# A change to a kernel

A Trainium2 kernel in Tile. Each change is traced through the code before it is run; then its result is given, and at the end why.

## The inputs

From the reference program:

~~~python
D_MODEL = 1024
BATCH = 1
SEQ = 256
DEPTH = 1
ATTN_HEADS = 8
HEAD_DIM = 64
ATTN_W = ATTN_HEADS * HEAD_DIM
MOBA_BLOCK = 256
MOBA_TOPK = 3
Q_CHUNK = 64
POOL_GROUPS = 4
POOL_GROUP_W = 128
POOL_W = POOL_GROUPS * POOL_GROUP_W
POOL_WINDOWS = (2, 4, 8, 16)
NUM_BUCKETS = 32
MAX_DISTANCE = 128
D_FF = 2816
CONV_W = 3
EPS = 1e-6
IN_W = 3 * ATTN_W + POOL_W + 2 * D_MODEL
DEPTH_2 = 2
N_MIXERS = 2
A_Q_HEADS = D_MODEL // HEAD_DIM
A_KV_HEADS = A_Q_HEADS // 4
A_GROUP = A_Q_HEADS // A_KV_HEADS
WINDOW = 128
B_HEADS = D_MODEL // HEAD_DIM
BLOCK = 128
REL_BUCKETS = 32
REL_MAX_DIST = 128
FORGET_BIAS_INIT = 2.0
N_A_LAYERS = (DEPTH_2 + 1) // 2
N_B_LAYERS = DEPTH_2 // 2
A_IN = (A_Q_HEADS + 2 * A_KV_HEADS) * HEAD_DIM
B_IN = 3 * B_HEADS * HEAD_DIM + B_HEADS
_drawn_inputs = setup_inputs
def setup_inputs(seed=0):
    out = dict(first_inputs(seed))
    for name, value in second_inputs(seed + 1).items():
        if name != "x":
            out[name + "_2"] = value
    return out
def setup_inputs(seed=0):
    import zlib
    import numpy as np
    out = dict(_drawn_inputs(seed))
    spreads = {}
    factors = {'ada_b': 3.575,
     'norm1_g': 8.0,
     'q_norm_g': 8.0,
     'k_norm_g': 8.0,
     'rel_bias': 8.0,
     'pool_scale': 8.0,
     'w_branch_attn': 6.409,
     'norm2_g': 8.0,
     'conv_b': 8.0,
     'norm_g_2': 7.436,
     'swa_q_g_2': 8.0,
     'swa_k_g_2': 8.0,
     'swa_sink_2': 64.0,
     'fox_b_f_2': 28.769,
     'fox_q_g_2': 8.0,
     'fox_k_g_2': 8.0}
    for name, (base, spread) in spreads.items():
        noise = np.random.default_rng([zlib.crc32(name.encode()), seed]).standard_normal(out[name].shape)
        drawn = base * np.exp(spread * noise) if base else spread * noise
        out[name] = __import__('jax').numpy.asarray(drawn.astype(out[name].dtype))
    for name, factor in factors.items():
        out[name] = (out[name] * factor).astype(out[name].dtype)
    return out
~~~

## The kernel

This version passes the check below. Parts that the changes do not touch are left out, as marked.

~~~python
from collections import deque
from contextlib import ExitStack
import numpy as np
import concourse.bass as bass
from concourse import mybir
F32 = mybir.dt.float32
F32R = mybir.dt.float32r
AF = mybir.ActivationFunctionType
ALU = mybir.AluOpType
AX = mybir.AxisListType
P = 128
S = 256
D = 1024
KT = 8
DFF = 2816
FT = 22
EPS = 1e-6
NEG = -1e30
RING = 5
UNITS = 6
POOL_WINDOWS = (2, 4, 8, 16)
_SM = [
    ("c", 8), ("c2", 8), ("adab", 48), ("adab2", 144), ("n1g", 8), ("n2g", 8), ("ng2", 48),
# ... lines 24 to 26 left out
_CS = [("ident", 128), ("flip", 128), ("tri", 256), ("mask", 256), ("inv", 64)]
_OH = 766
def _cols(spec):
    at, out = 0, {}
    for n, w in spec:
        out[n] = (at, at + w)
        at += w
    return out, at
SMC, NSM = _cols(_SM)
CSC, NCS = _cols(_CS)
class K:
    def __init__(self, ctx, tc, a, out):
        self.tc, self.nc, self.a, self.out = tc, tc.nc, a, out
        ctx.enter_context(tc.manual_schedule())
        PS = bass.MemoryType.PSUM
        ep = lambda name, bufs=1, **k: ctx.enter_context(tc.tile_pool(name=name, bufs=bufs, **k))
# ... lines 43 to 55 left out
        self.n_unit = 0
        self.used = 0
        self.ready = deque()
        self.side = deque()
        self.aux = []
        self.deferred = []
        self.credit = 0.0
        self.rate = 1.0
        self.pair = {}
        self.mods = {}
    def add_w(self, src, cols, cuts):
        self.items.append(dict(kind="w", src=src, cols=cols, cuts=cuts))
    def add_ada(self, pair, k, mode):
        self.items.append(dict(kind="ada", src=self.a["ada1" if pair < 3 else "ada2"][pair if pair < 3 else pair - 3, k],
                               cols=2048, pair=pair, k=k, mode=mode))
    def pump(self):
        while self.n_dma < len(self.items) and (self.n_dma < RING or self.items[self.n_dma - RING].get("done")):
            it = self.items[self.n_dma]
            if self.n_dma in self.hooks:
                self.hooks.pop(self.n_dma)()
            t = self.wr.tile([P, 2048], F32, name=f"w{self.n_dma}", tag="w")
            self.nc.sync.dma_start(t[:, : it["cols"]], it["src"])
            it["tile"] = t
            self.n_dma += 1
    def prep_one(self, fill=False):
        if self.n_prep >= len(self.items):
            return False
        self.pump()
        it = self.items[self.n_prep]
        if "tile" not in it:
            return False
        if it["kind"] == "ada":
            if it["mode"] == "pe" and not fill:
                return False
            self.ada(it)
            it["done"] = True
            self.n_prep += 1
            self.pump()
            return True
        if self.n_unit >= self.used + UNITS:
            return False
        j = it.setdefault("at", 0)
        lo_c, hi_c = it["cuts"][j], it["cuts"][j + 1]
        n = hi_c - lo_c
        hi = self.sp.tile([P, 1024], F32R, name=f"h{self.n_unit}", tag="uh")
        lo = self.sp.tile([P, 1024], F32R, name=f"l{self.n_unit}", tag="ul")
        src = it["tile"][:, lo_c:hi_c]
        self.nc.scalar.copy(hi[:, :n], src)
        self.nc.vector.tensor_tensor(lo[:, :n], src, hi[:, :n].bitcast(F32), op=ALU.subtract)
        self.ready.append((hi, lo, n))
        self.n_unit += 1
        it["at"] = j + 1
        if j + 2 == len(it["cuts"]):
            it["done"] = True
            self.n_prep += 1
        self.pump()
        return True
    def prep(self, n=1):
        while n and self.prep_one():
            n -= 1
    def unit(self):
        while not self.ready:
            assert self.prep_one(True), "the stream stands still"
        return self.ready.popleft()
    def tick(self):
        self.aux_step()
        self.prep_one()
        self.credit = self.credit + self.rate if self.side else 0.0
        while self.credit >= 1:
            self.credit -= 1
            self.side_step()
    def side_step(self):
        while self.side:
            try:
                next(self.side[0])
                return True
            except StopIteration:
                self.side.popleft()
        return False
    def aux_step(self):
        for g in list(self.aux):
            if next(g, self) is self:
                self.aux.remove(g)
    def flush_side(self):
        while self.aux or self.side:
            self.aux_step()
            self.side_step()
    def soon(self, g):
        if next(g, self) is not self:
            self.aux.append(g)
    def run_deferred(self):
        for f in self.deferred:
            f()
        self.deferred = []
    def sm(self, name, j=0, w=1):
        lo = SMC[name][0] + j
        return self.smt[:, lo : lo + w]
    def cs(self, name, lo=0, hi=None):
        b, e = CSC[name]
        return self.cst[:, b + lo : e if hi is None else b + hi]
    def ptile(self, tag, bufs=1, cols=512, name=None):
        return self.ps.tile([P, cols], F32, name=name or tag, tag=tag, bufs=bufs)
    def mm(self):
        t = self.ps.tile([P, 2, 512], F32, name="mm", tag="mm", bufs=2)[:, :, :S]
        return t, [t[:, 0], t[:, 1]]
    def wtile(self, shape, tag, bufs, dt=F32):
        return self.wk.tile(shape, dt, name=tag, tag=tag, bufs=bufs)
    def split(self, hi, lo, src):
        self.nc.scalar.copy(hi, src)
        self.soon(self.low(hi, lo, src))
    def low(self, hi, lo, src):
        yield
        self.nc.vector.tensor_tensor(lo, src, hi.bitcast(F32), op=ALU.subtract)
    def ada(self, it):
        nc, p, k = self.nc, it["pair"], it["k"]
        st = self.pair.setdefault(p, dict(acc=False, pe=None, part=False, n=0))
        w = it["tile"]
        block2 = p >= 3
        if it["mode"] == "pe":
            if st["pe"] is None:
                st["pe"] = self.ptile("O")
                st["first"] = True
            rep = self.crep[1 if block2 else 0]
            for g in range(4):
                nc.tensor.matmul(st["pe"][32 * g : 32 * g + 32, :], rep[:, k, :], w[:, g * 512 : g * 512 + 512],
                                 start=st["first"], stop=it["last"], skip_group_check=True)
            st["first"] = False
            if it["last"]:
                if k == 7 and not st["acc"] and not st["part"]:
                    pass
                else:
                    if st["part"]:
                        nc.vector.tensor_tensor(self.modacc, st["pe"], self.modacc, op=ALU.add)
                    else:
                        nc.vector.tensor_copy(self.modacc, st["pe"])
                    st["part"] = True
                    st["pe"] = None
        else:
            c = self.cact[:, (8 if block2 else 0) + k : (8 if block2 else 0) + k + 1]
            if st["acc"]:
                nc.vector.scalar_tensor_tensor(self.acc, w, c, self.acc, op0=ALU.mult, op1=ALU.add)
            else:
                nc.vector.tensor_scalar(self.acc, w, c, None, op0=ALU.mult)
            st["acc"] = True
        st["n"] += 1
        if st["n"] == 8:
            if it["mode"] == "pe":
                self.ada_done(p)
            else:
                self.deferred.append(lambda: self.ada_done(p))
    def ada_done(self, p):
# ... lines 207 to 219 left out
        mod = self.cp.tile([P, 16], F32, name=f"mod{p}", tag=f"mod{p}")
        bias = self.sm("adab", p * 16, 16) if p < 3 else self.sm("adab2", (p - 3) * 16, 16)
        nc.vector.tensor_tensor(mod, tr.rearrange("p (b j) -> p b j", j=32)[:, :, 0], bias, op=ALU.add)
        for i in range(2):
# ... lines 224 to 236 left out
            if what == "a":
                g32 = self.cp.tile([P, 8], F32, name=f"g32{p}", tag=f"g32{p}{i}")
# ... lines 239 to 260 left out
    def warm(self):
        self.nc.scalar.activation(self.junk, self.ones[:, :1], AF.Abs_reciprocal_sqrt)
    def rstd(self):
        nc = self.nc
        eps = 1024 * EPS
        y = self.wtile([P, S], "ny", 1)
        nc.scalar.activation(y, self.ss[:, :S], AF.Abs_reciprocal_sqrt, bias=self.eps)
        t = self.wtile([P, S], "nu", 1)
        nc.vector.scalar_tensor_tensor(t, y, -0.5, y, op0=ALU.mult, op1=ALU.mult)
        nc.vector.scalar_tensor_tensor(t, self.ss[:, :S], eps, t, op0=ALU.add, op1=ALU.mult)
        nc.vector.scalar_tensor_tensor(y, t, 1.5, y, op0=ALU.add, op1=ALU.mult)
        return y
    def norm(self, key, y):
# ... lines 274 to 277 left out
        for n in range(KT + 1):
            if n < KT:
                t = self.wtile([P, S], "nt", 3)
                nc.vector.scalar_tensor_tensor(t, self.x[n], a[:, n : n + 1], y, op0=ALU.mult, op1=ALU.mult)
                hh = self.hp.tile([P, S], F32R, name=f"hh{n}", tag=f"hh{n}")
                nc.scalar.activation(hh, t, AF.Identity, bias=b[:, n : n + 1])
                ts.append((t, hh))
            if n:
                t, hh = ts[n - 1]
                hl = self.hp.tile([P, S], F32R, name=f"hl{n - 1}", tag=f"hl{n - 1}")
                nc.vector.scalar_tensor_tensor(hl, t, b[:, n - 1 : n], hh.bitcast(F32), op0=ALU.add, op1=ALU.subtract)
                self.h.append((hh, hl))
    def ws(self, outs, xs, start=True, stop=True, wide=256, unit=None):
        hi, lo, n = unit or self.unit()
        rows = n // wide
        assert rows == len(xs)
        for r in range(rows):
            xh, xl = xs[r]
            for j, o in enumerate(outs):
                c = r * wide + j * P
                a, z = start and r == 0, stop and r == rows - 1
                self.nc.tensor.matmul(o, hi[:, c : c + P], xh, start=a, stop=False)
                self.nc.tensor.matmul(o, hi[:, c : c + P], xl, start=False, stop=False)
                self.nc.tensor.matmul(o, lo[:, c : c + P], xh, start=False, stop=z)
            if r == rows - 1:
                self.used += 1
            self.tick()
    def xs(self, outs, xs, start=True, stop=True):
        hi, lo, n = self.unit()
        rows = n // 256
        for r in range(rows):
            xh, xl = xs[r]
            wh, wl = hi[:, r * 256 : r * 256 + 256], lo[:, r * 256 : r * 256 + 256]
            for j, o in enumerate(outs):
                t = slice(j * P, j * P + P)
                a, z = start and r == 0, stop and r == rows - 1
                self.nc.tensor.matmul(o, xh[:, t], wh, start=a, stop=False)
                self.nc.tensor.matmul(o, xh[:, t], wl, start=False, stop=False)
                self.nc.tensor.matmul(o, xl[:, t], wh, start=False, stop=z)
            if r == rows - 1:
                self.used += 1
            self.tick()
    def proj(self, how):
        self.run_deferred()
        both, outs = self.mm()
        how(outs, self.h[:4], stop=False)
        how(outs, self.h[4:], start=False)
        return both
    def ffn(self, gate, after, conv=False):
        nc = self.nc
        ar = [self.ar.tile([P, 8, 2, S], F32R, name=f"g{i}", tag=f"ar{i}") for i in range(3)]
        gh = lambda i: (ar[i // 8][:, i % 8, 0, :], ar[i // 8][:, i % 8, 1, :])
# ... lines 330 to 350 left out
        for j in range(4):
            _, outs = self.mm()
            us = [4, 4, 4, 4, 3, 3]
            at = 0
            for n, u in enumerate(us):
                if n % 2 == 0:
                    self.run_deferred()
                self.ws(outs, [gh(at + q) for q in range(u)], start=n == 0, stop=n == 5)
                at += u
            if j == 3:
                self.fill(2)
            self.resid(outs, j, gate)
            after(j)
    def resid(self, outs, j, gate):
        g = self.mods[gate]
        for i in range(2):
            n = 2 * j + i
            self.nc.vector.scalar_tensor_tensor(self.x[n], outs[i], g[:, n : n + 1], self.x[n], op0=ALU.mult, op1=ALU.add)
    def to_norm(self, key):
        def f(j):
            if j == 2:
                self.warm()
            self.square(2 * j)
            self.square(2 * j + 1)
            if j == 3:
                self.norm(key, self.rstd())
                self.fill(9)
        return f
    def to_out(self, j):
        for n in (2 * j, 2 * j + 1):
            self.nc.sync.dma_start(self.out[n * P : n * P + P, :], self.x[n])
    def fill(self, n=4):
        while n and self.n_prep < len(self.items) and self.items[self.n_prep]["kind"] == "ada" and self.items[self.n_prep]["mode"] == "pe":
            if not self.prep_one(True):
                break
            n -= 1
    def qk(self, both, dst, gains, then=None, by="ident"):
        nc = self.nc
        sq = self.wtile([P, 2, 256], "sq", 2)
        nc.scalar.activation(sq, both, AF.Square)
        r = self.wtile([P, 8], "r8", 2)
        nc.vector.tensor_reduce(r, sq.rearrange("p t (h d) -> p (t h) d", d=64), axis=AX.X, op=ALU.add)
        nc.vector.tensor_scalar(r, r, 64 * EPS, None, op0=ALU.add)
        nc.gpsimd.tensor_tensor(r, r, self.mhalf, op=ALU.pow)
        yield
        yield
        yield
        qn = self.wtile([P, 2, 256], "qn", 2)
        for t in range(2):
            nc.vector.tensor_tensor(qn[:, t].rearrange("p (h d) -> p h d", d=64), both[:, t].rearrange("p (h d) -> p h d", d=64),
                                    r[:, 4 * t : 4 * t + 4].unsqueeze(2).broadcast_to([P, 4, 64]), op=ALU.mult)
        yield
        yield
        ps = self.ptile("T")
        for j in range(2):
            for t in range(2):
                nc.tensor.transpose(ps[:, j * 256 + t * P : j * 256 + t * P + P], qn[:, t, j * P : j * P + P], self.cs(by))
        for d, g in zip(dst, gains):
            nc.scalar.activation(d, ps.rearrange("p (j s) -> p j s", j=2), AF.Identity, scale=g)
        if then is not None:
            then()
    def heads(self, pairs):
        prev = None
        for pr in pairs + [None]:
            if pr is not None:
                self.scores(pr)
                yield
            if prev is not None:
                for i in range(2):
                    self.turn(prev, i)
                    yield
                self.values(prev)
                yield
            prev = pr
    def scores(self, pr):
        nc = self.nc
        pr["s"] = []
        for i in range(2):
            ps = self.ptile("S", 2)
            nc.tensor.matmul(ps[:, 0:128], pr["qT"][:, 0:128], pr["kz"][i][:, 0:128], start=True, stop=True, skip_group_check=True)
            nc.tensor.matmul(ps[:, 128:384], pr["qT"][:, 128:256], pr["kz"][i], start=True, stop=True, skip_group_check=True)
            pr["s"].append(ps)
        pr["p"] = []
        for i in range(2):
            ps = pr["s"][i]
            b0, b1 = pr["bias"][i]()
            p = self.wtile([P, 384], "p", 4)
            st = self.wtile([P, 6], "st", 4)
            nm, den = st[:, 0:2], st[:, 2:4]
            sink = pr.get("sink")
            init = 3e38 if sink is None else self.nsink[:, sink[i] : sink[i] + 1]
            nc.vector.tensor_tensor_reduce(p[:, 0:128], ps[:, 0:128], b0, -1.0, init, ALU.add, ALU.min, nm[:, 0:1])
            nc.vector.tensor_tensor_reduce(p[:, 128:384], ps[:, 128:384], b1, -1.0, init, ALU.add, ALU.min, nm[:, 1:2])
            if sink is not None:
                nc.vector.tensor_scalar(st[:, 4:6], nm, self.sm("sink", sink[i]), None, op0=ALU.add)
                nc.scalar.activation(st[:, 4:6], st[:, 4:6], AF.Exp)
            nc.scalar.activation(p[:, 0:128], p[:, 0:128], AF.Exp, bias=nm[:, 0:1], scale=-1.0, accum_out=den[:, 0:1])
            nc.scalar.activation(p[:, 128:384], p[:, 128:384], AF.Exp, bias=nm[:, 1:2], scale=-1.0, accum_out=den[:, 1:2])
            pr["p"].append((p, st))
        for p, st in pr["p"]:
            den = st[:, 2:4]
            if pr.get("sink") is not None:
                nc.vector.tensor_tensor(den, den, st[:, 4:6], op=ALU.add)
            nc.vector.reciprocal(den, den)
            nc.vector.tensor_scalar(p[:, 0:128], p[:, 0:128], den[:, 0:1], None, op0=ALU.mult)
            nc.vector.tensor_scalar(p[:, 128:384], p[:, 128:384], den[:, 1:2], None, op0=ALU.mult)
    def turn(self, pr, i):
        nc = self.nc
        p = pr["p"][i][0]
        ps = self.ptile("T")
        for j in range(3):
            nc.tensor.transpose(ps[:, j * P : j * P + P], p[:, j * P : j * P + P], self.cs(pr["by"]))
        pt = self.wtile([P, 384], "pt", 2)
        nc.scalar.copy(pt, ps[:, :384])
        pr.setdefault("pt", []).append(pt)
    def values(self, pr):
        nc = self.nc
        o = self.ptile("O")
        for i in range(2):
            nc.tensor.matmul(o[64 * i : 64 * i + 64, 0:256], pr["v"][i][:, 0], pr["pt"][i][:, 0:256],
                             start=True, stop=False, skip_group_check=True)
        for i in range(2):
            nc.tensor.matmul(o[64 * i : 64 * i + 64, 128:256], pr["v"][i][:, 1], pr["pt"][i][:, 256:384],
                             start=False, stop=True, skip_group_check=True)
        self.split(*pr["dst"], o[:, :S])
    def toeplitz(self, rel, rows, oh, name):
        nc = self.nc
        h = rel.shape[-1]
        ps = self.ptile("T")
        nc.tensor.matmul(ps[:h, :383], rel[:33], oh[:33], start=True, stop=True)
        t = self.wtile([P, 384], "pt", 2)
        nc.vector.tensor_copy(t[:h, :383], ps[:h, :383])
        scr = self.dr.tile([h, 383], F32, name=name)
        nc.gpsimd.dma_start(scr, t[:h, :383])
        return scr
    def load_bias(self, dst, scr, h):
        s = scr[:]
        self.nc.gpsimd.dma_start(dst, bass.AP(tensor=s.tensor, offset=s.offset, ap=[[1, P], [383, h], [1, S]]))
    def setup(self):
        nc, a = self.nc, self.a
        cp = self.cp
        self.smt = cp.tile([P, NSM], F32, name="smt")
        nc.sync.dma_start(self.smt, a["small"])
        self.x = []
        xt = self.xp.tile([P, KT, S], F32, name="xt")
        nc.sync.dma_start(xt, a["x"])
        self.x = [xt[:, n, :] for n in range(KT)]
        self.cst = cp.tile([P, NCS], F32, name="cst")
        self.ones = cp.tile([P, P], F32, name="ones")
        nc.vector.memset(self.ones, 1.0)
        self.mhalf = cp.tile([P, 8], F32, name="mhalf")
        nc.vector.memset(self.mhalf, -0.5)
        self.eps = cp.tile([P, 1], F32, name="eps")
        nc.vector.memset(self.eps, 1024 * EPS)
        self.junk = cp.tile([P, 1], F32, name="junk")
        self.acc = cp.tile([P, 2048], F32, name="acc")
        self.modacc = cp.tile([P, 512], F32, name="modacc")
        self.cact = cp.tile([P, 16], F32, name="cact")
        nc.scalar.activation(self.cact, self.sm("c", 0, 16), AF.Silu)
        self.crep = []
        for i in range(2):
            t = cp.tile([P, 8, 32], F32, name=f"crep{i}")
            nc.vector.tensor_copy(t, self.cact[:, 8 * i : 8 * i + 8].unsqueeze(2).broadcast_to([P, 8, 32]))
            self.crep.append(t)
        self.nsink = cp.tile([P, 16], F32, name="nsink")
        nc.vector.tensor_scalar(self.nsink, self.sm("sink", 0, 16), -1.0, None, op0=ALU.mult)
        self.kg = {}
        for n in ("kg", "skg", "fkg"):
            t = cp.tile([P, 2], F32, name=f"{n}2")
# ... lines 520 to 524 left out
    def load_consts(self):
        nc = self.nc
        nc.sync.dma_start(self.cst, self.a["consts"])
        self.oh = self.ar.tile([P, _OH], F32, name="oh", tag="ar0")
        nc.sync.dma_start(self.oh[:33], self.a["onehot"])
    def biases(self):
        self.scr1 = self.toeplitz(self.sm("rb", 0, 8), 33, self.oh[:, 0:383], "scr1")
        self.scr2 = self.toeplitz(self.sm("rb2", 0, 16), 33, self.oh[:, 383:766], "scr2")
    def block1_mixer(self, key, gate, after):
        nc = self.nc
        ar1 = self.ar.tile([P, 16, S], F32R, name="b1b", tag="ar1")
        at = [(ar1[:, 2 * i], ar1[:, 2 * i + 1]) for i in range(4)]
        pl = [(ar1[:, 8 + 2 * i], ar1[:, 9 + 2 * i]) for i in range(4)]
        ar2 = self.ar.tile([P, 16, S], F32, name="b1c", tag="ar2")
        for g in range(2):
# ... lines 540 to 544 left out
            if g == 0:
                self.biases()
                ar0 = self.ar.tile([P, 16, S], F32, name="b1a", tag="ar0")
# ... lines 548 to 551 left out
            for j in range(2):
                hs = [4 * g + 2 * j + s for s in range(2)]
                pairs.append(dict(
                    qT=qT[:, j], kz=[kz[s][:, j] for s in range(2)],
                    v=[v[:, :, (2 * j + s) * 64 : (2 * j + s) * 64 + 64] for s in range(2)],
                    bias=[lambda h=h: (bt[:, h, 128:256], bt[:, h, 0:256]) for h in hs],
                    dst=at[2 * g + j], by="flip"))
            self.side.append(self.heads(pairs))
        ext = [self.wtile([P, 384], "d", 2)[:, : 16 + S] for i in range(2)]
        for e in ext:
            nc.vector.memset(e[:, :16], 0.0)
        for i in range(2):
            outs = self.proj(self.ws)
            self.soon(self.pool(outs, i, ext, pl))
        self.rate = 1.0
# ... lines 567 to 575 left out
        mt = self.ar.tile([P, 2, 8, S], F32R, name="b1m", tag="ar2")
        m = [(mt[:, 0, i], mt[:, 1, i]) for i in range(8)]
        for ch in range(2):
            for src, gt in ((at, sga), (pl, sgp)):
                for np_ in range(2):
                    self.run_deferred()
                    both, outs = self.mm()
                    self.ws(outs, src)
                    n = slice(ch * 4 + np_ * 2, ch * 4 + np_ * 2 + 2)
                    nc.vector.tensor_tensor(gt[:, n], both, gt[:, n], op=ALU.mult)
                    if gt is sgp:
                        nc.vector.tensor_tensor(sga[:, n], sga[:, n], sgp[:, n], op=ALU.add)
                        self.split(mt[:, 0, n], mt[:, 1, n], sga[:, n])
        self.mix_out(m, gate, after)
    def pool(self, outs, i, ext, pl):
        nc = self.nc
        for j in range(2):
            g = 2 * i + j
            w = POOL_WINDOWS[g]
            pt = self.wtile([P, S], "nt", 3)
            nc.scalar.copy(pt, outs[:, j])
            nc.scalar.copy(ext[0][:, 16:], outs[:, j])
            cur, d = 0, 1
            while d < w:
                nc.vector.tensor_tensor(ext[1 - cur][:, 16:], ext[cur][:, 16:], ext[cur][:, 16 - d : 16 - d + S], op=ALU.add)
                cur, d = 1 - cur, 2 * d
            e = ext[cur]
            z = self.wtile([P, S], "ny", 1)
            nc.vector.scalar_tensor_tensor(z, e[:, 16:], 1.0 / w, pt, op0=ALU.mult, op1=ALU.subtract)
            f = self.wtile([P, 16], "f16", 2)
            nc.vector.tensor_tensor(f, e[:, 16:32], self.cs("inv", 16 * g, 16 * g + 16), op=ALU.mult)
            nc.vector.tensor_tensor(z[:, :16], f, pt[:, :16], op=ALU.subtract)
            yield
            yield
            yield
            ps = self.ptile("T")
            nc.tensor.matmul(ps[:, :S], self.sm("poolw", 128 * g, 128), z, start=True, stop=True)
            t = self.wtile([P, S], "nu", 1)
            nc.scalar.activation(t, ps[:, :S], AF.Identity, scale=self.sm("psc", g))
            self.split(*pl[g], t)
            yield
    def tokens(self, v):
        self.nc.scalar.copy(v, self.proj(self.xs))
    def mix_out(self, at, gate, after):
        self.rate = 1.0
        self.run_deferred()
        us, outs = [], []
        for i in range(2):
            outs.append(self.mm()[1])
            us.append([self.unit() for _ in range(3)])
            self.ws(outs[i], at[:4], stop=False, unit=us[i][0])
            self.ws(outs[i], at[4:6], start=False, stop=False, unit=us[i][1])
        self.flush_side()
        for i in range(2):
            self.ws(outs[i], at[6:], start=False, unit=us[i][2])
            self.resid(outs[i], i, gate)
            after(i)
        for j in (2, 3):
            self.run_deferred()
            _, o = self.mm()
            self.ws(o, at[:4], stop=False)
            self.ws(o, at[4:6], start=False, stop=False)
            self.ws(o, at[6:], start=False)
            if j == 3:
                self.fill(2)
            self.resid(o, j, gate)
            after(j)
    def swa_mixer(self, gate, after):
        bt = self.ar.tile([P, 16, S], F32, name="swab", tag="ar0")
        self.load_bias(bt, self.scr2, 16)
        ar1 = self.ar.tile([P, 16, S], F32R, name="swaa", tag="ar1")
        at = [(ar1[:, 2 * i], ar1[:, 2 * i + 1]) for i in range(8)]
        ar2 = self.ar.tile([P, 16, S], F32, name="swac", tag="ar2")
        kz = [ar2[:, 2 * s : 2 * s + 2] for s in range(2)]
        v = ar2[:, 4:6]
        self.rate = 1.0
        self.soon(self.qk(self.proj(self.xs), kz, [self.kg["skg"][:, s : s + 1] for s in range(2)]))
        self.tokens(v)
        for i in range(4):
            qT = ar2[:, 6 + 2 * (i % 2) : 8 + 2 * (i % 2)]
            pairs = []
            for j in range(2):
                hs = [8 * (i // 2) + 4 * s + 2 * (i % 2) + j for s in range(2)]
                kv = [2 * (i // 2) + s for s in range(2)]
                pairs.append(dict(
                    qT=qT[:, j], kz=[kz[s][:, i // 2] for s in range(2)],
                    v=[v[:, :, u * 64 : u * 64 + 64] for u in kv],
                    bias=[lambda h=h: (bt[:, h, 128:256], bt[:, h, 0:256]) for h in hs],
                    sink=hs, dst=at[2 * i + j], by="flip"))
            self.soon(self.qk(self.proj(self.xs), [qT], [self.sm("sqg")], by="flip",
                              then=lambda pairs=pairs: self.side.append(self.heads(pairs))))
        self.mix_out(at, gate, after)
    def fox_gates(self, o, fb, fq):
        nc = self.nc
        x = self.wtile([P, S], "ny", 1)[:16]
        nc.scalar.activation(x, o[:16], AF.Identity, bias=self.sm("fb")[:16])
        e = self.wtile([P, S], "nu", 1)[:16]
        nc.vector.scalar_tensor_tensor(e, x, -1.0, x, op0=ALU.mult, op1=ALU.max)
        nc.scalar.activation(e, e, AF.Exp, scale=-1.0)
        nc.scalar.activation(e, e, AF.Ln, bias=self.ones[:16, :1])
        yield
        nc.vector.scalar_tensor_tensor(x, x, 0.0, e, op0=ALU.min, op1=ALU.subtract)
        yield
        ps = self.ptile("T")
        for t in range(2):
            nc.tensor.transpose(ps[:, 16 * t : 16 * t + 16], x[:, t * P : t * P + P], self.cs("ident", 0, 16)[:16])
        lf = self.wtile([P, 2, 16], "lf", 1)
        nc.vector.tensor_copy(lf, ps[:, :32].rearrange("p (t h) -> p t h", t=2))
        yield
        tri = self.cs("tri")
        ps = self.ptile("T")
        nc.tensor.matmul(ps[:16, :S], lf[:, 0], tri, start=True, stop=False, skip_group_check=True)
        nc.tensor.matmul(ps[:16, P:S], lf[:, 1], tri[:, :P], start=False, stop=True, skip_group_check=True)
        nf = self.wtile([P, S], "nt", 3)[:16]
        nc.vector.tensor_scalar(nf, ps[:16, :S], -1.0, None, op0=ALU.mult)
        scr = self.dr.tile([16, S], F32, name="scrf")
        nc.gpsimd.dma_start(scr, nf)
        s = scr[:]
        nc.gpsimd.dma_start(fb, bass.AP(tensor=s.tensor, offset=s.offset, ap=[[0, P], [S, 16], [1, S]]))
        yield
        ps = self.ptile("T")
        nc.tensor.matmul(ps[:, 0:16], tri[:, :P], lf[:, 0], start=True, stop=True, skip_group_check=True)
        nc.tensor.matmul(ps[:, 16:32], self.ones, lf[:, 0], start=True, stop=False, skip_group_check=True)
        nc.tensor.matmul(ps[:, 16:32], tri[:, :P], lf[:, 1], start=False, stop=True, skip_group_check=True)
        nc.vector.tensor_copy(fq, ps[:, :32].rearrange("p (t h) -> p t h", t=2))
    def fox_bias(self, h, fb, fq):
        nc = self.nc
        d = self.wtile([P, 384], "d", 2)
        mask = self.cs("mask")
        nc.vector.scalar_tensor_tensor(d[:, 0:128], fb[:, h, 0:128], fq[:, 0, h : h + 1], mask[:, 128:256], op0=ALU.add, op1=ALU.add)
        nc.vector.scalar_tensor_tensor(d[:, 128:384], fb[:, h], fq[:, 1, h : h + 1], mask, op0=ALU.add, op1=ALU.add)
        return d[:, 0:128], d[:, 128:384]
    def fox_mixer(self, gate, after):
        fb = self.ar.tile([P, 16, S], F32, name="foxb", tag="ar0")
        ar1 = self.ar.tile([P, 16, S], F32R, name="foxa", tag="ar1")
        at = [(ar1[:, 2 * i], ar1[:, 2 * i + 1]) for i in range(8)]
        ar2 = self.ar.tile([P, 16, S], F32, name="foxc", tag="ar2")
        fq = self.wtile([P, 2, 16], "fq", 1)
        self.run_deferred()
        o = self.mm()[1][0]
        self.ws([o], self.h, wide=P)
        self.soon(self.fox_gates(o, fb, fq))
        for g in range(4):
            b = 8 * (g % 2)
            qT, v = ar2[:, b : b + 2], ar2[:, b + 6 : b + 8]
            kz = [ar2[:, b + 2 + 2 * s : b + 4 + 2 * s] for s in range(2)]
            self.rate = 0.5
            self.soon(self.qk(self.proj(self.xs), [qT], [self.sm("fqg")]))
            self.soon(self.qk(self.proj(self.xs), kz, [self.kg["fkg"][:, s : s + 1] for s in range(2)]))
            self.tokens(v)
            pairs = []
            for j in range(2):
                hs = [4 * g + 2 * j + s for s in range(2)]
                pairs.append(dict(
                    qT=qT[:, j], kz=[kz[s][:, j] for s in range(2)],
                    v=[v[:, :, (2 * j + s) * 64 : (2 * j + s) * 64 + 64] for s in range(2)],
                    bias=[lambda h=h: self.fox_bias(h, fb, fq) for h in hs],
                    dst=at[2 * g + j], by="ident"))
            self.side.append(self.heads(pairs))
        self.mix_out(at, gate, after)
FULL = [0, 1024, 2048]
OUT = [0, 1024, 1536, 2048]
def stream(k, a):
    def up(t):
        return [(t[i], 2048, FULL) for i in range(FT)]
    def down(t):
        return [(t[j, :, lo * 256 : hi * 256], (hi - lo) * 256, [0, (hi - lo) * 128, (hi - lo) * 256])
                for j in range(4) for lo, hi in ((0, 8), (8, 16), (16, 22))]
    def whole(t, n, cuts=FULL):
        return [(t[i], cuts[-1], cuts) for i in range(n)]
    br = [(a[n][c], 2048, FULL) for c in range(2) for n in ("wba", "wbp")]
    phases = [
        (whole(a["w_in"], 16) + br + whole(a["w_out"], 4, OUT), 16, 23),
        (up(a["w_up"]) + down(a["w_down"]), 9, 20),
        (up(a["w13"][0]) + down(a["w2"][0]), 18, 31),
        (whole(a["swa_in"], 6) + whole(a["swa_out"], 4, OUT), 7, 7),
        (up(a["w13"][1]) + down(a["w2"][1]), 16, 25),
        (up(a["w13"][2]) + down(a["w2"][2]), 17, 33),
        ([(a["fox_f"], 1024, [0, 1024])] + whole(a["fox_in"], 12) + whole(a["fox_out"], 4, OUT), 5, 11),
        (up(a["w13"][3]) + down(a["w2"][3]), 0, 0),
    ]
    todo = deque((p, q) for p in range(1, 12) for q in range(8))
    for q in range(8):
        k.add_ada(0, q, "pe")
    for i, (ws, n, by) in enumerate(phases):
        cluster = 0 if i == 0 else min(5, n)
        first = 2 if i == 0 else 4
        rest = n - cluster
        at = {}
        for r in range(rest):
            c = first + int(r * (by - first) / rest)
            at[c] = at.get(c, 0) + 1
        for c, w in enumerate(ws):
            if c == 3:
                for _ in range(cluster):
                    k.add_ada(*todo.popleft(), "pe")
            for _ in range(at.get(c, 0)):
                k.add_ada(*todo.popleft(), "ve")
            k.add_w(*w)
    assert not todo
    its = k.items
    for i, it in enumerate(its):
        if it["kind"] == "ada":
            nx = its[i + 1] if i + 1 < len(its) else {}
            it["last"] = not (nx.get("kind") == "ada" and nx["mode"] == it["mode"] and nx["pair"] == it["pair"])
# ... lines 781 to 793 left out
        for _ in range(7):
# ... lines 795 to 821 left out
def _bucket(dist):
    n = np.maximum(dist, 0)
    nf = np.maximum(n, 1).astype(np.float32)
    large = 16 + (np.log(nf / np.float32(16)) / np.float32(np.log(8.0)) * np.float32(16)).astype(np.int32)
    return np.where(n < 16, n, np.minimum(large, 31))
def _lay(i):
    f = lambda n: np.asarray(i[n])
    vec = lambda v: v.reshape(-1, P).T
    rep = lambda v: np.tile(v.reshape(-1), 2).reshape(P, 1)
    def cols(w):
        r, n = w.shape
        return np.ascontiguousarray(w.reshape(r // P, P, n // 256, 256).transpose(2, 1, 0, 3)).reshape(n // 256, P, r * 2)
    def up(w):
        return np.ascontiguousarray(w.reshape(8, P, 2, FT, P).transpose(3, 1, 0, 2, 4)).reshape(FT, P, 2048)
    def branch(w):
        return np.ascontiguousarray(w.reshape(4, P, 2, 2, 256).transpose(2, 1, 3, 0, 4)).reshape(2, P, 2048)
    def ada(w):
        v = w.shape[1] // D
        return w.reshape(8, P, v // 2, 2, 8, 4, 32).transpose(2, 0, 1, 5, 3, 4, 6)
# ... lines 841 to 843 left out
    w = f("ada_w_2")
    a["ada2"] = np.ascontiguousarray(ada(np.concatenate([w[0], w[1]], axis=1))).reshape(9, 8, P, 2048)
    w = f("w_in")[0]
    order = [w[:, 512 * s + 256 * g : 512 * s + 256 * g + 256] for g in range(2) for s in range(3)]
    a["w_in"] = cols(np.concatenate(order + [w[:, 1536:]], axis=1))
    a["wba"], a["wbp"] = branch(f("w_branch_attn")[0]), branch(f("w_branch_pool")[0])
    a["w_out"] = cols(f("w_out")[0])
    a["w_up"], a["w_down"] = up(f("w_up")[0]), cols(f("w_down")[0])
    w = f("ffn_w13_2")
    a["w13"] = np.stack([up(w[l, j]) for l in range(2) for j in range(2)])
    w = f("ffn_w2_2")
    a["w2"] = np.stack([cols(w[l, j]) for l in range(2) for j in range(2)])
    heads = [8 * (q // 2) + 4 * s + 2 * (q % 2) + j for q in range(4) for j in range(2) for s in range(2)]
    w = f("swa_w_in_2")[0]
    q = w[:, :D].reshape(D, 16, 64)[:, heads].reshape(D, D)
    a["swa_in"] = cols(np.concatenate([w[:, D:], q], axis=1))
    a["swa_out"] = cols(f("swa_w_out_2")[0].reshape(16, 64, D)[heads].reshape(D, D))
    w = f("fox_w_in_2")[0]
    a["fox_f"] = np.zeros((P, 8, P), np.float32)
    a["fox_f"][:, :, :16] = w[:, 3 * D :].reshape(8, P, 16).transpose(1, 0, 2)
    a["fox_f"] = a["fox_f"].reshape(P, 1024)
    a["fox_in"] = cols(np.concatenate([w[:, D * s + 256 * g : D * s + 256 * g + 256] for g in range(4) for s in range(3)], axis=1))
    a["fox_out"] = cols(f("fox_w_out_2")[0])
    sm = np.zeros((P, NSM), np.float32)
    def put(n, v):
        lo, hi = SMC[n]
        sm[: v.shape[0], lo:hi] = v
    put("c", vec(f("c")[0]))
    put("c2", vec(f("c_2")[0]))
# ... lines 873 to 894 left out
        lo, hi = CSC[n]
# ... lines 896 to 904 left out
def kernel(**inputs):
    import concourse.bacc as _bacc
    import concourse.tile as _tile
    from concourse.bass_utils import run_bass_kernel_spmd as _run
    nc = _bacc.Bacc("TRN2", target_bir_lowering=False, num_devices=1)
    lay = _lay(inputs)
    a = {n: nc.dram_tensor(f"in_{n}", v.shape, F32, kind="ExternalInput").ap() for n, v in lay.items()}
    out = nc.dram_tensor("out_0_dram", (D, S), F32, kind="ExternalOutput").ap()
    with _tile.TileContext(nc) as tc:
        body(tc, a, out)
    r = _run(nc, [{f"in_{n}": v for n, v in lay.items()}], core_ids=[0])
    return np.ascontiguousarray(r.results[0]["out_0_dram"].T).reshape(1, S, D)
~~~

## The check

Each version is built for the chip and then run in the instruction-level simulator with its race detector on. The run must end, and the outputs must be finite and agree with the reference within bounds. A version can fail by a data race, a semaphore race, a deadlock, NaN or inf, wrong values, a read of memory that it has not written, or a refusal by the build. The simulator fills memory that was never written with NaN and refuses most reads of bytes that still belong to an earlier tile. Tile gives a tile its slot at its first write; tiles of one tag take their slots in the order in which the code first writes them, while other ready work may be reordered; a deadlock over slots is found when the kernel is built. The race detector takes semaphore waits and drains, with what follows from them, as order. Queue order serves between TensorE's matmuls and transposes, except in the row-tile case below; on another engine it does not order a compute instruction's write after an earlier compute instruction's read, whatever the distance. It also counts as data races, when nothing orders them, two engines on one PSUM bank and 32-partition quadrant, reads included; two matmuls from different row tiles of one tiling mode into one bank and quadrant; and two Pool instructions in which different Q7 cores both read or both write the same 16 partitions, the cores being counted from each operand's start partition. A wait on an engine's compute instruction covers its earlier compute instructions. Most reads of SBUF or PSUM bytes last written under another tensor's name are refused, padding included.

## Change 1, to the kernel above

~~~diff
--- before.py
+++ after.py
@@ -16,8 +16,8 @@
 FT = 22
 EPS = 1e-6
 NEG = -1e30
-RING = 5
-UNITS = 6
+RING = 6
+UNITS = 5
 POOL_WINDOWS = (2, 4, 8, 16)
 _SM = [
     ("c", 8), ("c2", 8), ("adab", 48), ("adab2", 144), ("n1g", 8), ("n2g", 8), ("ng2", 48),
@@ -57,9 +57,12 @@
         self.used = 0
         self.ready = deque()
         self.side = deque()
+        self.pairs = deque()
+        self.n_done = 0
         self.aux = []
         self.deferred = []
         self.credit = 0.0
+        self.quiet = False
         self.rate = 1.0
         self.pair = {}
         self.mods = {}
@@ -119,7 +122,8 @@
         return self.ready.popleft()
     def tick(self):
         self.aux_step()
-        self.prep_one()
+        if not self.quiet:
+            self.prep_one()
         self.credit = self.credit + self.rate if self.side else 0.0
         while self.credit >= 1:
             self.credit -= 1
@@ -144,9 +148,9 @@
         if next(g, self) is not self:
             self.aux.append(g)
     def run_deferred(self):
-        for f in self.deferred:
+        todo, self.deferred = self.deferred, []
+        for f in todo:
             f()
-        self.deferred = []
     def sm(self, name, j=0, w=1):
         lo = SMC[name][0] + j
         return self.smt[:, lo : lo + w]
@@ -167,6 +171,7 @@
         yield
         self.nc.vector.tensor_tensor(lo, src, hi.bitcast(F32), op=ALU.subtract)
     def ada(self, it):
+        self.run_deferred()
         nc, p, k = self.nc, it["pair"], it["k"]
         st = self.pair.setdefault(p, dict(acc=False, pe=None, part=False, n=0))
         w = it["tile"]
@@ -287,20 +292,20 @@
                 hl = self.hp.tile([P, S], F32R, name=f"hl{n - 1}", tag=f"hl{n - 1}")
                 nc.vector.scalar_tensor_tensor(hl, t, b[:, n - 1 : n], hh.bitcast(F32), op0=ALU.add, op1=ALU.subtract)
                 self.h.append((hh, hl))
-    def ws(self, outs, xs, start=True, stop=True, wide=256, unit=None):
+    def ws(self, outs, xs, start=True, stop=True, wide=256, unit=None, base=0, used=1):
         hi, lo, n = unit or self.unit()
         rows = n // wide
         assert rows == len(xs)
         for r in range(rows):
             xh, xl = xs[r]
             for j, o in enumerate(outs):
-                c = r * wide + j * P
+                c = r * wide + base + j * P
                 a, z = start and r == 0, stop and r == rows - 1
                 self.nc.tensor.matmul(o, hi[:, c : c + P], xh, start=a, stop=False)
                 self.nc.tensor.matmul(o, hi[:, c : c + P], xl, start=False, stop=False)
                 self.nc.tensor.matmul(o, lo[:, c : c + P], xh, start=False, stop=z)
             if r == rows - 1:
-                self.used += 1
+                self.used += used
             self.tick()
     def xs(self, outs, xs, start=True, stop=True):
         hi, lo, n = self.unit()
@@ -355,15 +360,15 @@
             for n, u in enumerate(us):
                 if n % 2 == 0:
                     self.run_deferred()
-                self.ws(outs, [gh(at + q) for q in range(u)], start=n == 0, stop=n == 5)
+                xs = [gh(at + q) for q in range(u)]
                 at += u
-            if j == 3:
-                self.fill(2)
-            self.resid(outs, j, gate)
-            after(j)
-    def resid(self, outs, j, gate):
+                if n < 5:
+                    self.ws(outs, xs, start=n == 0, stop=False)
+                else:
+                    self.finish(outs, xs, j, gate, after)
+    def resid(self, outs, j, gate, only=None):
         g = self.mods[gate]
-        for i in range(2):
+        for i in range(2) if only is None else (only,):
             n = 2 * j + i
             self.nc.vector.scalar_tensor_tensor(self.x[n], outs[i], g[:, n : n + 1], self.x[n], op0=ALU.mult, op1=ALU.add)
     def to_norm(self, key):
@@ -401,6 +406,8 @@
                                     r[:, 4 * t : 4 * t + 4].unsqueeze(2).broadcast_to([P, 4, 64]), op=ALU.mult)
         yield
         yield
+        yield
+        yield
         ps = self.ptile("T")
         for j in range(2):
             for t in range(2):
@@ -409,9 +416,14 @@
             nc.scalar.activation(d, ps.rearrange("p (j s) -> p j s", j=2), AF.Identity, scale=g)
         if then is not None:
             then()
-    def heads(self, pairs):
+    def attend(self, pairs):
+        self.pairs.extend(pairs)
+        if not self.side:
+            self.side.append(self.heads())
+    def heads(self):
         prev = None
-        for pr in pairs + [None]:
+        while self.pairs or prev:
+            pr = self.pairs.popleft() if self.pairs else None
             if pr is not None:
                 self.scores(pr)
                 yield
@@ -420,8 +432,15 @@
                     self.turn(prev, i)
                     yield
                 self.values(prev)
+                self.n_done += 1
                 yield
             prev = pr
+    def need(self, n):
+        while self.n_done < n:
+            self.aux_step()
+            self.side_step()
+        while self.aux:
+            self.aux_step()
     def scores(self, pr):
         nc = self.nc
         pr["s"] = []
@@ -556,7 +575,7 @@
                     v=[v[:, :, (2 * j + s) * 64 : (2 * j + s) * 64 + 64] for s in range(2)],
                     bias=[lambda h=h: (bt[:, h, 128:256], bt[:, h, 0:256]) for h in hs],
                     dst=at[2 * g + j], by="flip"))
-            self.side.append(self.heads(pairs))
+            self.attend(pairs)
         ext = [self.wtile([P, 384], "d", 2)[:, : 16 + S] for i in range(2)]
         for e in ext:
             nc.vector.memset(e[:, :16], 0.0)
@@ -586,7 +605,7 @@
                     if gt is sgp:
                         nc.vector.tensor_tensor(sga[:, n], sga[:, n], sgp[:, n], op=ALU.add)
                         self.split(mt[:, 0, n], mt[:, 1, n], sga[:, n])
-        self.mix_out(m, gate, after)
+        self.mix_out(m, gate, after, 0)
     def pool(self, outs, i, ext, pl):
         nc = self.nc
         for j in range(2):
@@ -616,30 +635,42 @@
             yield
     def tokens(self, v):
         self.nc.scalar.copy(v, self.proj(self.xs))
-    def mix_out(self, at, gate, after):
+    def mix_out(self, at, gate, after, late=8):
         self.rate = 1.0
         self.run_deferred()
-        us, outs = [], []
+        outs = []
         for i in range(2):
             outs.append(self.mm()[1])
-            us.append([self.unit() for _ in range(3)])
-            self.ws(outs[i], at[:4], stop=False, unit=us[i][0])
-            self.ws(outs[i], at[4:6], start=False, stop=False, unit=us[i][1])
+            self.need(min(late, 3))
+            self.ws(outs[i], at[0:3], stop=False)
+            self.need(min(late, 6))
+            self.ws(outs[i], at[3:6], start=False, stop=False)
         self.flush_side()
+        hi, lo, n = self.unit()
         for i in range(2):
-            self.ws(outs[i], at[6:], start=False, unit=us[i][2])
+            c = slice(512 * i, 512 * i + 512)
+            self.ws(outs[i], at[6:], start=False, unit=(hi[:, c], lo[:, c], 512), used=i)
             self.resid(outs[i], i, gate)
             after(i)
         for j in (2, 3):
             self.run_deferred()
             _, o = self.mm()
             self.ws(o, at[:4], stop=False)
-            self.ws(o, at[4:6], start=False, stop=False)
-            self.ws(o, at[6:], start=False)
-            if j == 3:
-                self.fill(2)
-            self.resid(o, j, gate)
-            after(j)
+            self.finish(o, at[4:], j, gate, after)
+    def finish(self, outs, xs, j, gate, after):
+        if j < 3:
+            self.ws(outs, xs, start=False)
+            self.resid(outs, j, gate)
+        else:
+            u = self.unit()
+            self.quiet = True
+            for i in range(2):
+                self.ws(outs[i : i + 1], xs, start=False, unit=u, wide=256, base=i * P, used=i)
+                if i == 1:
+                    self.fill(2)
+                self.resid(outs, j, gate, i)
+            self.quiet = False
+        after(j)
     def swa_mixer(self, gate, after):
         bt = self.ar.tile([P, 16, S], F32, name="swab", tag="ar0")
         self.load_bias(bt, self.scr2, 16)
@@ -648,7 +679,7 @@
         ar2 = self.ar.tile([P, 16, S], F32, name="swac", tag="ar2")
         kz = [ar2[:, 2 * s : 2 * s + 2] for s in range(2)]
         v = ar2[:, 4:6]
-        self.rate = 1.0
+        self.rate, self.n_done = 1.15, 0
         self.soon(self.qk(self.proj(self.xs), kz, [self.kg["skg"][:, s : s + 1] for s in range(2)]))
         self.tokens(v)
         for i in range(4):
@@ -663,7 +694,7 @@
                     bias=[lambda h=h: (bt[:, h, 128:256], bt[:, h, 0:256]) for h in hs],
                     sink=hs, dst=at[2 * i + j], by="flip"))
             self.soon(self.qk(self.proj(self.xs), [qT], [self.sm("sqg")], by="flip",
-                              then=lambda pairs=pairs: self.side.append(self.heads(pairs))))
+                              then=lambda pairs=pairs: self.attend(pairs)))
         self.mix_out(at, gate, after)
     def fox_gates(self, o, fb, fq):
         nc = self.nc
@@ -711,6 +742,7 @@
         at = [(ar1[:, 2 * i], ar1[:, 2 * i + 1]) for i in range(8)]
         ar2 = self.ar.tile([P, 16, S], F32, name="foxc", tag="ar2")
         fq = self.wtile([P, 2, 16], "fq", 1)
+        self.rate, self.n_done = 0.5, 0
         self.run_deferred()
         o = self.mm()[1][0]
         self.ws([o], self.h, wide=P)
@@ -719,7 +751,6 @@
             b = 8 * (g % 2)
             qT, v = ar2[:, b : b + 2], ar2[:, b + 6 : b + 8]
             kz = [ar2[:, b + 2 + 2 * s : b + 4 + 2 * s] for s in range(2)]
-            self.rate = 0.5
             self.soon(self.qk(self.proj(self.xs), [qT], [self.sm("fqg")]))
             self.soon(self.qk(self.proj(self.xs), kz, [self.kg["fkg"][:, s : s + 1] for s in range(2)]))
             self.tokens(v)
@@ -731,36 +762,35 @@
                     v=[v[:, :, (2 * j + s) * 64 : (2 * j + s) * 64 + 64] for s in range(2)],
                     bias=[lambda h=h: self.fox_bias(h, fb, fq) for h in hs],
                     dst=at[2 * g + j], by="ident"))
-            self.side.append(self.heads(pairs))
+            self.attend(pairs)
         self.mix_out(at, gate, after)
 FULL = [0, 1024, 2048]
-OUT = [0, 1024, 1536, 2048]
 def stream(k, a):
     def up(t):
         return [(t[i], 2048, FULL) for i in range(FT)]
     def down(t):
         return [(t[j, :, lo * 256 : hi * 256], (hi - lo) * 256, [0, (hi - lo) * 128, (hi - lo) * 256])
                 for j in range(4) for lo, hi in ((0, 8), (8, 16), (16, 22))]
-    def whole(t, n, cuts=FULL):
-        return [(t[i], cuts[-1], cuts) for i in range(n)]
+    def whole(t, n):
+        return [(t[i], 2048, FULL) for i in range(n)]
+    def out(t):
+        first = [(t[0][:, c : c + 1536], 1536, [0, 768, 1536]) for c in (0, 1536)] + [(t[0][:, 3072:], 1024, [0, 1024])]
+        return first + [(t[1][:, c : c + 2048], 2048, FULL) for c in (0, 2048)]
     br = [(a[n][c], 2048, FULL) for c in range(2) for n in ("wba", "wbp")]
     phases = [
-        (whole(a["w_in"], 16) + br + whole(a["w_out"], 4, OUT), 16, 23),
-        (up(a["w_up"]) + down(a["w_down"]), 9, 20),
-        (up(a["w13"][0]) + down(a["w2"][0]), 18, 31),
-        (whole(a["swa_in"], 6) + whole(a["swa_out"], 4, OUT), 7, 7),
-        (up(a["w13"][1]) + down(a["w2"][1]), 16, 25),
-        (up(a["w13"][2]) + down(a["w2"][2]), 17, 33),
-        ([(a["fox_f"], 1024, [0, 1024])] + whole(a["fox_in"], 12) + whole(a["fox_out"], 4, OUT), 5, 11),
-        (up(a["w13"][3]) + down(a["w2"][3]), 0, 0),
+        (whole(a["w_in"], 16) + br + out(a["w_out"]), 0, 16, 6, 22),
+        (up(a["w_up"]) + down(a["w_down"]), 5, 4, 22, 29),
+        (up(a["w13"][0]) + down(a["w2"][0]), 5, 13, 4, 31),
+        (whole(a["swa_in"], 6) + out(a["swa_out"]), 5, 2, 6, 8),
+        (up(a["w13"][1]) + down(a["w2"][1]), 5, 11, 4, 25),
+        (up(a["w13"][2]) + down(a["w2"][2]), 5, 12, 4, 33),
+        ([(a["fox_f"], 1024, [0, 1024])] + whole(a["fox_in"], 12) + out(a["fox_out"]), 5, 0, 4, 11),
+        (up(a["w13"][3]) + down(a["w2"][3]), 0, 0, 0, 0),
     ]
     todo = deque((p, q) for p in range(1, 12) for q in range(8))
     for q in range(8):
         k.add_ada(0, q, "pe")
-    for i, (ws, n, by) in enumerate(phases):
-        cluster = 0 if i == 0 else min(5, n)
-        first = 2 if i == 0 else 4
-        rest = n - cluster
+    for ws, cluster, rest, first, by in phases:
         at = {}
         for r in range(rest):
             c = first + int(r * (by - first) / rest)
@@ -831,6 +861,11 @@
     def cols(w):
         r, n = w.shape
         return np.ascontiguousarray(w.reshape(r // P, P, n // 256, 256).transpose(2, 1, 0, 3)).reshape(n // 256, P, r * 2)
+    def out(w):
+        a = w.reshape(8, P, 4, 256)
+        c = lambda j, lo, hi: a[lo:hi, :, j].transpose(1, 0, 2).reshape(P, -1)
+        first = [c(0, 0, 6), c(1, 0, 6), c(0, 6, 8), c(1, 6, 8)]
+        return np.stack([np.concatenate(first, 1), np.concatenate([c(2, 0, 8), c(3, 0, 8)], 1)])
     def up(w):
         return np.ascontiguousarray(w.reshape(8, P, 2, FT, P).transpose(3, 1, 0, 2, 4)).reshape(FT, P, 2048)
     def branch(w):
@@ -847,7 +882,7 @@
     order = [w[:, 512 * s + 256 * g : 512 * s + 256 * g + 256] for g in range(2) for s in range(3)]
     a["w_in"] = cols(np.concatenate(order + [w[:, 1536:]], axis=1))
     a["wba"], a["wbp"] = branch(f("w_branch_attn")[0]), branch(f("w_branch_pool")[0])
-    a["w_out"] = cols(f("w_out")[0])
+    a["w_out"] = out(f("w_out")[0])
     a["w_up"], a["w_down"] = up(f("w_up")[0]), cols(f("w_down")[0])
     w = f("ffn_w13_2")
     a["w13"] = np.stack([up(w[l, j]) for l in range(2) for j in range(2)])
@@ -857,13 +892,13 @@
     w = f("swa_w_in_2")[0]
     q = w[:, :D].reshape(D, 16, 64)[:, heads].reshape(D, D)
     a["swa_in"] = cols(np.concatenate([w[:, D:], q], axis=1))
-    a["swa_out"] = cols(f("swa_w_out_2")[0].reshape(16, 64, D)[heads].reshape(D, D))
+    a["swa_out"] = out(f("swa_w_out_2")[0].reshape(16, 64, D)[heads].reshape(D, D))
     w = f("fox_w_in_2")[0]
     a["fox_f"] = np.zeros((P, 8, P), np.float32)
     a["fox_f"][:, :, :16] = w[:, 3 * D :].reshape(8, P, 16).transpose(1, 0, 2)
     a["fox_f"] = a["fox_f"].reshape(P, 1024)
     a["fox_in"] = cols(np.concatenate([w[:, D * s + 256 * g : D * s + 256 * g + 256] for g in range(4) for s in range(3)], axis=1))
-    a["fox_out"] = cols(f("fox_w_out_2")[0])
+    a["fox_out"] = out(f("fox_w_out_2")[0])
     sm = np.zeros((P, NSM), np.float32)
     def put(n, v):
         lo, hi = SMC[n]
~~~

### Trace

1. Hunks in order.
- `RING = 6`, `UNITS = 5`: stream window and unit window, pool tags "w", "uh", "ul".
- `__init__`: adds `pairs`, `n_done`, `quiet`.
- `tick`: skips `prep_one` while `quiet`.
- `run_deferred`: swaps the list first; `ada` now calls it.
- `ws`: `base`, `used`; the ffn tail moves to `finish`; `resid` gains `only`.
- `qk`: two more yields, 7 in all.
- `heads` becomes one generator over `self.pairs`; `attend` and `need` are new.
- `mix_out`: splits 3+3+2 rows for column pairs 0 and 1, 4+4 for 2 and 3.
- `swa_mixer`, `fox_mixer`: rate and `n_done` reset.
- `stream` and `_lay`: `out` layout and a table of ada placement.

2. Space. One "w" slot is 2048 × 4 = 8 KiB. One unit is hi plus lo, 4 + 4 = 8 KiB. If the pools are sized by the two constants, one slot is gained and one lost, net zero. The pool lines are left out, so this rests on the constants.

3. Does any code hold more than five units? The old `mix_out` popped six before finishing. The new one pops one at a time. The shared third unit is popped once, `used=i` adds 0 then 1, and `prep_one` stops at `self.n_unit >= self.used + UNITS`. It therefore still counts as live during the i=0 ticks, and its slot is not rewritten before the i=1 matmuls. In `finish` with j=3, `u = self.unit()` likewise adds 0 then 1. No unit is requested between the two halves.

4. Can the stream stand still? The cluster sits before weight 3 of a phase, behind six units in most phases. With five allowed, `fill` may find a weight at `n_prep` and do nothing. The pe items are then met in `unit()`, whose `prep_one(True)` takes them. By then `ready` is empty and all earlier units are used, so the assert holds. The cluster runs later, but it does run.

5. Does that later cluster collide on PSUM tag "O"? `values` leaves `low` pending, which reads `o` after one yield. In swa the cluster precedes item 3, the projection of q1; q0's `qk` attends only at tick 7 of that projection, so no `values` has run. In fox, item 3 is v of g=0, and `attend` follows `tokens(v)`. Each cluster is also consumed in one `unit()` call if not filled, so no `values` falls inside it.

6. Layout of `out`. `a[lo:hi, :, j].transpose(1, 0, 2)` gives P × rows × 256. Row 0 of the stack is 1536 + 1536 + 512 + 512 = 4096 wide; row 1 is 2048 + 2048 = 4096, so `np.stack` has equal shapes. `stream` cuts 0:1536, 1536:3072, 3072:4096, then two of 2048. Units are 768, 768 (pair 0), 768, 768 (pair 1), 1024 shared, then 1024 × 4.

7. Do the rows match? `at[0:3]` with 768 // 256 = 3 holds, and `at[3:6]` also. The shared unit's columns 0:512 are pair 0, rows 6 and 7; 512:1024 are pair 1. The tuple gives n=512, rows=2, against `at[6:]` of length 2. For j=2 and 3, `at[:4]` and `at[4:]` match 1024. In the ffn, the last cut is 768, rows 3, `us[5]` = 3. All asserts hold.

8. Accumulation flags. Pair 0: the first `ws` starts, the second has start=False and stop=False, the shared one ends. In `finish`, j=3, i=1: `outs[1:2]` with base 128 reads c = 128, 384, ..., the second output tile's columns; start=False. `resid(..., i)` reads `outs[0]` while TensorE writes `outs[1]`. `mm` makes [P, 2, 512] fp32, so each half is its own 2 KiB bank. The Trainium skill (PSUM) puts collisions at bank × quadrant, and different banks run clean.

9. Are at rows complete when read? `heads` increments `n_done` after `values` has emitted `split`, whose `low` is in `aux`. `need(3)` loops to `n_done >= 3` and then drains `aux`, so at[0..2] hi and lo are both emitted. `need(6)` covers at[3..5], `flush_side` covers 6 and 7. Pairs go in order 2i+j. `n_done` starts at 0 in both mixers. Block 1 passes late=0; its `need(0)` drains only `aux`, where the `low` of `mt` waits.

10. Does draining `aux` overwrite a live qT in swa? q3's `qk` writes the half that q1 used. Rate 1.15: q0 attends at tick 7 of q1's projection, S00 then S01 by tick 8, credit 0.3. In q2's ticks 1 to 6 there are seven steps: T, T, V, T, T, V, and the stop. q1 attends at tick 7, scores at ticks 7 and 8. During q3 the same happens, so `n_done` = 4 on entering `mix_out` and q1's scores are emitted. The drained write of q3 harms nothing. q2 overwrites q0's half at tick 7 of q3, also after V01.

11. The extra yields. `soon` runs to yield 1; aux call 7 emits the transposes. A projection has 8 ticks, so kz completes inside `tokens(v)` in fox, before `attend`. "qn" has two buffers and successive `qk` do not overlap. `both` is still read at aux call 3; `mm` slots rotate after two projections. In `mix_out`, `outs[0]` takes q2's slot and `outs[1]` takes q3's, first written after `need` has drained q3.

12. Chained `heads`. At S(n+1) the live "p" tiles are two old and two new, against `bufs=4`; "st" needs no more. "pt" has two, both read by `values` before the next turns. An exhausted queue ends the generator when `prev` is None; a suspended one rechecks `self.pairs`. Fox needs 8 steps per g and gets 12 from 24 ticks at 0.5, so g+2's overwrite follows g's reads. `tick` resets credit only when `side` is empty, with no lost pair.

13. Ada totals: 16 + 9 + 18 + 7 + 16 + 17 + 5 + 0 = 88 = 11 × 8. Phase totals and clusters equal the old ones. Phase 0 places pairs 1 and 2 at c=6..21; pair 2 ends before item 21, whose units j-pair 1 uses, and `run_deferred` at j=2 precedes the norm. Phase 1: pair 3 ends at c=25 and pair 4 begins at 27; `ada` runs `ada_done(3)` before rewriting `self.acc`. Pair 6 and pair 11 end in the forced clusters of swa and fox, before their norms. `ada_done` is partly left out, so which PSUM tag it takes is not traced. Called from `tick` it comes after `aux_step`, so a pending `low` has been emitted.

14. `quiet` suppresses only `prep_one`; `aux_step` continues. It is cleared before `after(3)`. Hooks are keyed by item index and may fire one slot earlier; those lines and the start-up loop are left out.

15. Weighing. No printed access reads early, overwrites a live tile or misses a producer. The riskiest new access is the early read of `at[0:3]` before the heads are flushed, closed by `while self.n_done < n` with the `aux` drain. Next is the unit shared over two `ws` calls, closed by `used=i`. What remains open is the hidden hook code and `ada_done`. The forecast is a pass.

Verdict before the run: it passes the check (chance of passing: 82 in 100).

### Result

The version passed the check.

## Why change 1 passed

A near version read memory that it had not written, or went out of bounds:

~~~text
RuntimeError: Attempt to read data for sbuf tensor swaa_6835 (id: 842) accessed memory that's potentially conflicting with
  - g1_4588 (line 330, 
~~~

From that version to this one (the hunks that bear on the fault; 10 others are left out):

~~~diff
--- before.py
+++ after.py
@@ -58,4 +58,6 @@
         self.ready = deque()
         self.side = deque()
+        self.pairs = deque()
+        self.n_done = 0
         self.aux = []
         self.deferred = []
@@ -425,6 +433,13 @@
                     yield
                 self.values(prev)
+                self.n_done += 1
                 yield
             prev = pr
+    def need(self, n):
+        while self.n_done < n:
+            self.aux_step()
+            self.side_step()
+        while self.aux:
+            self.aux_step()
     def scores(self, pr):
         nc = self.nc
@@ -621,5 +636,5 @@
     def tokens(self, v):
         self.nc.scalar.copy(v, self.proj(self.xs))
-    def mix_out(self, at, gate, after):
+    def mix_out(self, at, gate, after, late=8):
         self.rate = 1.0
         self.run_deferred()
@@ -627,5 +642,7 @@
         for i in range(2):
             outs.append(self.mm()[1])
+            self.need(min(late, 3))
             self.ws(outs[i], at[0:3], stop=False)
+            self.need(min(late, 6))
             self.ws(outs[i], at[3:6], start=False, stop=False)
         self.flush_side()
~~~

The easiest place to break is `mix_out`, which multiplies attention rows before `flush_side`. Python emission order decides whether a row has a writer before its read.

`self.need(min(late, 6))` keeps it right. It steps the generators until six `values` calls are emitted, then drains `aux`, where each `low` waits. Hence `at[3:6]` is whole before its matmuls.

The near version has no `need` calls. Its `qk` and its rate are not printed: the count takes the seven yields of this version, and rates 1.0 and 1.15 give the same steps. By hand count, q2's pairs attend at tick 7 of q3's projection. Two ticks there, three from `at[0:3]` and two from rows 3 and 4 give seven steps before `at[5]` is read. Its `values` is the eighth (S, S, T, T, V, T, T, V). The matmul read bytes of `swaa` that nothing had written under that name, still those of ffn tile `g1` in tag `ar1`. The message names both tiles, and `at[5]` is the likely row.

The first kernel had two fewer yields in `qk` and took `at[:4]` first. That gave nine steps before `at[5]`, so both halves were emitted. The rule is the checker's, shown by the message: most reads of bytes that still belong to an earlier tile are refused.

On a chip. No chip run of this version is shown, and a pass in the simulator leaves that open.

The trace in hindsight. The forecast was right. Step 9 decided it: `need(6)` covers `at[3..5]` and the `aux` drain covers their low halves. Step 10's count agrees: `n_done` is 4 on entry, so `need(3)` only drains `aux`, the three ticks of `at[0:3]` bring it to 5, and `need(6)` forces the second q2 pair. No count is false, but step 15 names the wrong rows as the riskiest: `at[0:3]` was already written on entry to `mix_out`, and the row that needed the gate was `at[5]`. Step 2 rested on left-out pool lines, step 13 on the partly hidden `ada_done`, and step 14 on hidden hooks. The pass settles those doubts for the check only.

To carry over. When yields are added to a generator or an early matmul takes different rows, count generator steps up to each row's read. Look for a gate that forces both the high write and the delayed low write to be emitted first.
